# A change to a kernel

A Trainium2 kernel in Tile. Each change is traced through the code before it is run; then its result is given, and at the end why.

## The inputs

From the reference program:

~~~python
D_MODEL = 2048
BATCH = 1
SEQ = 512
DEPTH = 1
CTX_LEN = 256
GRID_W = 64
N_MIXERS = 2
N_HEADS = 16
HEAD_DIM = D_MODEL // N_HEADS
WIN_ROWS = 8
WIN_COLS = 16
Q_COLS = 16
K_COLS = Q_COLS + WIN_COLS
POOL_WINDOWS = (2, 4, 8, 16)
N_POOL_GROUPS = len(POOL_WINDOWS)
POOL_GROUP = D_MODEL // N_POOL_GROUPS
D_FF = -(-8 * D_MODEL // (3 * 256)) * 256
N_ADA = 6
LN_EPS = 1e-5
DN_ALPHA = (2 * DEPTH) ** 0.25
DN_BETA = (8 * DEPTH) ** -0.25
N_NA_LAYERS = len([i for i in range(DEPTH) if i % N_MIXERS == 0])
N_POOL_LAYERS = DEPTH - N_NA_LAYERS
kernel_name = "hybrid_natten_pool_deepnorm_dit"
_drawn_inputs = setup_inputs
def setup_inputs(seed: int = 0) -> dict:
    key = jax.random.key(seed)
    ks = jax.random.split(key, 20)
    f32 = jnp.float32
    def nrm(k, shape, s):
        return jax.random.normal(k, shape, f32) * s
    v_scale = jnp.concatenate([jnp.ones((2 * D_MODEL,), f32), jnp.full((D_MODEL,), DN_BETA, f32)])
    return {
        "x": nrm(ks[0], (BATCH, SEQ, D_MODEL), 1.0),
        "c": nrm(ks[1], (BATCH, D_MODEL), 1.0),
        "ctx": nrm(ks[2], (BATCH, CTX_LEN, D_MODEL), 1.0),
        "c_ctx": nrm(ks[3], (D_MODEL,), 1.0),
        "ada_w": nrm(ks[4], (DEPTH, D_MODEL, N_ADA * D_MODEL), 0.5 * D_MODEL ** -0.5),
        "ada_b": nrm(ks[5], (DEPTH, N_ADA * D_MODEL), 0.02),
        "ln_mix_g": 1.0 + nrm(ks[6], (DEPTH, D_MODEL), 0.02),
        "ln_mix_b": nrm(ks[7], (DEPTH, D_MODEL), 0.02),
        "ln_ffn_g": 1.0 + nrm(ks[8], (DEPTH, D_MODEL), 0.02),
        "ln_ffn_b": nrm(ks[9], (DEPTH, D_MODEL), 0.02),
        "na_w_qkv": nrm(ks[10], (N_NA_LAYERS, D_MODEL, 3 * D_MODEL), D_MODEL ** -0.5) * v_scale,
        "na_w_o": nrm(ks[11], (N_NA_LAYERS, D_MODEL, D_MODEL), DN_BETA * D_MODEL ** -0.5),
        "na_rpb": nrm(ks[12], (N_NA_LAYERS, N_HEADS, 2 * WIN_ROWS - 1, 2 * WIN_COLS - 1), 0.1),
        "pool_w": nrm(ks[13], (N_POOL_LAYERS, N_POOL_GROUPS, POOL_GROUP, POOL_GROUP), DN_BETA * POOL_GROUP ** -0.5),
        "pool_scale": 1.0 + nrm(ks[14], (N_POOL_LAYERS, D_MODEL), 0.05),
        "ffn_w_in": nrm(ks[15], (DEPTH, D_MODEL, 2 * D_FF), D_MODEL ** -0.5),
        "ffn_w_out": nrm(ks[16], (DEPTH, D_FF, D_MODEL), DN_BETA * D_FF ** -0.5),
    }
def setup_inputs(seed=0):
    import zlib
    import numpy as np
    out = dict(_drawn_inputs(seed))
    spreads = {}
    factors = {'ctx': 7.255,
     'c_ctx': 3.069,
     'ada_b': 6.55,
     'ln_mix_g': 2.779,
     'ln_mix_b': 2.808,
     'ln_ffn_g': 23.764,
     'ln_ffn_b': 22.959,
     'na_rpb': 200.0}
    for name, (base, spread) in spreads.items():
        noise = np.random.default_rng([zlib.crc32(name.encode()), seed]).standard_normal(out[name].shape)
        drawn = base * np.exp(spread * noise) if base else spread * noise
        out[name] = __import__('jax').numpy.asarray(drawn.astype(out[name].dtype))
    for name, factor in factors.items():
        out[name] = (out[name] * factor).astype(out[name].dtype)
    return out
~~~

## The kernel

This version passes the check below. Parts that the changes do not touch are left out, as marked.

~~~python
from contextlib import ExitStack
import numpy as np
import concourse.bass as bass
import concourse.tile as tile
from concourse import mybir
from concourse.masks import make_identity
F32 = mybir.dt.float32
F32R = mybir.dt.float32r
AF = mybir.ActivationFunctionType
ALU = mybir.AluOpType
AX = mybir.AxisListType
PSUM = bass.MemoryType.PSUM
DRAM = bass.MemoryType.DRAM
P = 128
D = 2048
KT = D // P
T = 512
# ... lines 18 to 23 left out
ALPHA = 2.0 ** 0.25
# ... lines 25 to 27 left out
RP = 48
RPLEN = 15 * RP + 16
U = 1024
HT = T // 2
F0 = 3
PARTS = ((0, 8), (8, 7), (15, 7))
RAWBUFS = {"wraw": None, "r11": 2, "r22": 2, "r21": 1, "r12": 1}
GROUPS = {0: (0, 1), 1: (0, 1, 2), 2: (1, 2, 3), 3: (2, 3)}
MOFF = {0: (384, 256), 1: (0, 384), 2: (0, 384), 3: (640, 256)}
def build(tc, ins, out):
    nc = tc.nc
    with ExitStack() as top:
        base = top.enter_context(tc.tile_pool(name="base", bufs=1))
        wp = top.enter_context(tc.tile_pool(name="wp", bufs=3))
        dp = top.enter_context(tc.tile_pool(name="dp", bufs=1, space=DRAM))
        psp = top.enter_context(tc.tile_pool(name="psp", bufs=1, space=PSUM))
        def bank(i, name):
            return psp.tile([P, T], F32, tag=f"b{i}", name=name)
        turn = {"mm": 0, "all": 0}
# ... lines 47 to 49 left out
        def any_bank(name):
            turn["all"] += 1
            return bank((turn["all"] - 1) % 8, name)
        act_hi = [None] * KT
        act_lo = [None] * KT
        ablk = [None] * 4
        def new_act(k, n):
            if k % 4 == 0:
                ablk[k // 4] = base.tile([P, 4, 2, T], F32R, tag=f"a{k // 4}", name=f"a{k // 4}_{n}")
            act_hi[k], act_lo[k] = (ablk[k // 4][:, k % 4, i] for i in range(2))
            return act_hi[k], act_lo[k]
        def split(hi, lo, src):
            nc.scalar.copy(hi, src)
            nc.vector.tensor_tensor(out=lo, in0=src, in1=hi.bitcast(F32), op=ALU.subtract)
        def mm(ps, a, b, start, stop):
            nc.tensor.matmul(ps, a, b, start=start, stop=stop, skip_group_check=True)
        def mm3(ps, ah, al, bh, bl, start, stop):
            mm(ps, ah, bh, start, False)
            mm(ps, ah, bl, False, False)
            mm(ps, al, bh, False, stop)
        rp = [None]
        rtags = [["wraw"], 0]
        def raw_tile(name, tag=None):
            if tag is None:
                tag = rtags[0][rtags[1] % len(rtags[0])]
                rtags[1] += 1
            return rp[0].tile([P, U], F32, tag=tag, name=f"wr_{name}", bufs=RAWBUFS.get(tag))
        def pieces(raw, name, n=U):
            hi = wp.tile([P, U], F32R, tag="whi", name=f"wh_{name}")
# ... lines 79 to 81 left out
        def unit(src, name, n=U):
            raw = raw_tile(name)
            nc.sync.dma_start(raw[:, :n], src)
            return pieces(raw, name, n)
# ... lines 86 to 95 left out
        ones = base.tile([P, P], F32, name="ones")
        nc.gpsimd.memset(ones, 1.0 / D)
        eps_t = base.tile([P, 1], F32, name="eps_t")
        nc.gpsimd.memset(eps_t, EPS)
        eps_sq = base.tile([P, 1], F32, name="eps_sq")
# ... lines 101 to 126 left out
        with ExitStack() as ph1:
# ... lines 128 to 131 left out
                return [pa.tile([P, T], F32R, tag=f"q{i}", name=f"q{h}_{i}", bufs=2) for i in "hl"]
            def new_k(h):
                return [pa.tile([P, T + C], F32R, tag=f"k{i}", name=f"k{h}_{i}", bufs=2) for i in "hl"]
            def new_v(hp):
                return [[pa.tile([P, 2 * P], F32R, tag=f"v{t}{i}", name=f"v{hp}_{t}{i}") for i in "hl"]
                        for t in range(6)]
# ... lines 138 to 191 left out
            with tc.tile_pool(name="p0", bufs=6) as p0:
# ... lines 193 to 218 left out
            def attn(h, q, k, v):
# ... lines 220 to 275 left out
                def pvm(i):
                    t = order[i]
                    th, tl, o, n = st["t", i]
                    if i == 0:
                        st["o"] = bank(7, f"o{h}")
                    mm3(st["o"][:, o:o + n], v[t][0][:, vs], v[t][1][:, vs], th[:, :n], tl[:, :n], i == 0, i == 5)
                def step(i):
                    if i < 6:
                        trans(i)
# ... lines 285 to 297 stand in the diff
                pend.extend(steps)
                rate[0], rate[1] = len(pend) / points, 0.0
            def pop():
# ... lines 301 to 359 left out
            for hp in range(1, NH // 2):
# ... lines 361 to 366 left out
                for i in range(2):
                    h = hp * 2 + i
                    q, k = new_q(h), new_k(h)
                    q_block(h, q)
                    ada_more(1)
                    k_block(h, k)
# ... lines 373 to 379 stand in the diff
                orw = orws[h // 2][:, h % 2 * T:h % 2 * T + T]
                nc.sync.dma_start(orw, oT[h])
                split(*new_act(h, "o"), orw)
            def wo_half(n, ps, u, hl=None, ks=range(8)):
                hi, lo = hl or unit(ins["w_o"][n, :, u * U:(u + 1) * U], f"o{n}_{u}")
                for kk in ks:
                    kt = u * 8 + kk
                    s_ = slice(kk * P, (kk + 1) * P)
                    mm3(ps, hi[:, s_], lo[:, s_], act_hi[kt], act_lo[kt], kt == 0, kt == KT - 1)
                    if kk % 2:
                        pop()
                return hi, lo
# ... lines 392 to 394 left out
            ys = [mm_bank(f"y{n}") for n in range(3)]
            for n in range(3):
                wo_half(n, ys[n], 0)
                if n == 0:
                    for h in range(8, NH - 1):
                        o_load(h)
            u1 = [wo_half(n, ys[n], 1, None, range(7)) for n in range(3)]
# ... lines 402 to 407 stand in the diff
            rp[0] = ph2.enter_context(tc.tile_pool(name="p2r", bufs=1))
            rtags[:] = [["r11", "r22", "r21", "r12"], 0]
            cst = p2.tile([P, 64], F32, name="cst")
            g1c, sh2, sc2p, g2c = (ada[:, 16 * i:16 * i + 16] for i in range(4))
            mg, mb, fg, fb = (pv[:, 64 + 16 * i:80 + 16 * i] for i in range(4))
            ag, ab, gg, gb = (cst[:, 16 * i:16 * i + 16] for i in range(4))
            nc.vector.tensor_scalar_mul(ag, mg, ALPHA)
            nc.vector.tensor_scalar_mul(ab, mb, ALPHA)
            nc.vector.tensor_tensor(out=gg, in0=mg, in1=sc2p, op=ALU.mult)
            nc.vector.tensor_tensor(out=gb, in0=mb, in1=sc2p, op=ALU.mult)
            nc.vector.tensor_tensor(out=gb, in0=gb, in1=sh2, op=ALU.add)
# ... lines 419 to 512 stand in the diff
                    if tag[0] == "a":
                        self.cuts = [(0, h, base.tile([P, 8, 2, HT], F32R, tag=tag, name=f"{s}_{name}"))]
                    else:
                        self.cuts = [(0, 7, px.tile([P, 7, 2, HT], F32R, tag=tag, name=f"{s}_{name}"))]
                        if h == 8:
                            self.cuts.append((7, 8, px.tile([P, 1, 2, HT], F32R, tag=f"{tag}k", name=f"{s}k_{name}")))
                def __call__(self, k, i):
                    for k0, k1, t in self.cuts:
                        if k < k1:
                            return t[:, k - k0, i]
                def fill(self, a, b, src):
# ... lines 524 to 533 stand in the diff
                if f % 2 == 0:
                    hid[q] = [cu_new(2 * q % 8 + i, f"h{q}_{i}").rearrange("p (c t) -> p c t", t=HT) for i in range(2)]
                return hid[q][0][:, f % 2 * 2:f % 2 * 2 + 2].rearrange("p c t -> p (c t)")
            def h_done(f):
# ... lines 538 to 544 left out
                for n, src in (("B11", b[:, 0]), ("B21", b[:, 2]), ("B22", b[:, 3]), ("T3", t[:, 0]), ("T2", t[:, 1]),
                               ("T1", t[:, 2]), ("T4", t[:, 3])):
                    nc.gpsimd.dma_start(setD[n][q], src)
            def glu(f, pg, pu):
                sg = h_tile(f)
# ... lines 550 to 619 stand in the diff
                def sub(self, out, a, b, op=ALU.subtract):
                    n = self.h * P
                    nc.vector.tensor_tensor(out=self.r[out][:, :n], in0=self.r[a][:, :n], in1=self.r[b][:, :n], op=op)
                def prep(self, p):
                    if p == "P4":
                        self.sub("21", "11", "21")
                    src = {"P1": "11", "P4": "22", "P7": "21", "P2": "12", "P6": "22", "P3": "12", "P5": "11"}[p]
# ... lines 627 to 633 left out
                def mul(self, p, mid=None):
# ... lines 635 to 647 left out
                def post(self, p):
                    b0, b1, b2 = self.ps
# ... lines 650 to 656 left out
                    elif p == "P5":
                        e = self.e
                        nc.vector.tensor_tensor(out=e[:, 0:2], in0=b1.rearrange("p (c t) -> p c t", t=HT),
                                                in1=e[:, 2:3].broadcast_to([P, 2, HT]), op=ALU.add)
                        nc.vector.tensor_tensor(out=e[:, 2], in0=b1[:, HA], in1=e[:, 1], op=ALU.add)
# ... lines 662 to 738 stand in the diff
                def square(self, n, cs):
                    sq = raw_tile(f"sqe{n}{cs.start}", "r11")[:, :HT]
                    nc.scalar.activation(sq, self.tile(n, cs), AF.Square)
# ... lines 742 to 753 stand in the diff
                    mm(ps[:, HA], ones, self.tile(n, cs), False, True)
# ... lines 755 to 767 stand in the diff
                def pair2(self, ap):
                    return ap.rearrange("p (n t) -> p n t", n=1).broadcast_to([P, 2, HT])
                def centre_pe(self, cs):
                    nmu = self.st[cs.start][3]
# ... lines 772 to 783 left out
                def recip(self, cs):
                    nc.vector.reciprocal(self.st[cs.start][2], self.st[cs.start][1])
                def apply(self, j, cs):
                    rs = self.st[cs.start][2]
                    src = self.two(j, cs)
                    if j in PEJ:
                        src = self.st[cs.start, j].rearrange("p (n t) -> p n t", n=2)
# ... lines 791 to 795 left out
                def mul(self, p):
                    Pair.mul(self, p, self.mid if p == "P5" else None)
                def mid(self):
                    self.sums0(HA)
                    self.sums1(1, HA, self.sqa)
                    self.var(HA)
# ... lines 802 to 808 stand in the diff
                    elif p == "P4":
                        self.acc(1, 0, b2[:, HB])
# ... lines 811 to 823 stand in the diff
                        self.acc(1, 1, b0[:, HB])
                        self.acc(0, 1, b0[:, HB])
                    elif p == "P5":
                        self.acc(1, 1, b1[:, HA])
# ... lines 828 to 841 stand in the diff
                        self.apply(j, HA)
                    self.var(HB)
                    for j in sb[3:]:
                        self.centre(j, HA)
# ... lines 846 to 850 left out
                    for j in sb[:3]:
                        self.centre(j, HB)
                        self.apply(j, HB)
                    for j in PEJ:
                        self.apply(j, HB)
# ... lines 856 to 867 stand in the diff
                    self.f0, self.h = PARTS[part]
                    self.cuts = ((0, 4), (4, self.h))
                def load(self):
                    self.z = {}
                    for i, p in enumerate(ORDER):
                        x = MOVES[p]
                        for c, (k0, k1) in enumerate(self.cuts):
                            t = cu_new((2 * i + c) % 8, f"z{self.part}_{x}{c}")[:, :(k1 - k0) * HT]
                            nc.sync.dma_start(k256(t), setD[x][self.f0 + k0:self.f0 + k1].rearrange("k p t -> p k t"))
                            self.z[x, c] = t
                        yield p
                def after(self, p):
# ... lines 880 to 886 stand in the diff
            pairs = [p for st in stages for p in st]
            ends = {}
            at = 0
# ... lines 890 to 924 stand in the diff
    for j, (off, n) in ((1, MOFF[1]), (0, MOFF[0]), (3, MOFF[3])):
        c = j * BAND + q
        ws = np.clip(c - 8, 0, COLS - 16)
        for d, g in enumerate(GROUPS[j]):
# ... lines 929 to 932 left out
def _lay(inp):
# ... lines 934 to 958 left out
    order = [2 * f + i for f0, h in PARTS for i in range(2) for f in range(f0, f0 + h)]
# ... lines 960 to 964 left out
    return r
def kernel(**inputs):
# ... lines 967 to 973 stand in the diff
    with tile.TileContext(nc) as tc:
        build(tc, aps, out)
# ... lines 976 to 979 left out
~~~

## The check

Each version is built for the chip and then run in the instruction-level simulator with its race detector on. The run must end, and the outputs must be finite and agree with the reference within bounds. A version can fail by a data race, a semaphore race, a deadlock, NaN or inf, wrong values, a read of memory that it has not written, or a refusal by the build. The simulator fills memory that was never written with NaN and refuses most reads of bytes that still belong to an earlier tile. Tile gives a tile its slot at its first write; tiles of one tag take their slots in the order in which the code first writes them, while other ready work may be reordered; a deadlock over slots is found when the kernel is built.

## Change 1, to the kernel above

~~~diff
--- before.py
+++ after.py
@@ -285,13 +285,15 @@
                     if i > 0:
                         pvm(i - 1)
                     if i == 6 and h == NH - 1:
-                        split(*new_act(h, "o"), st["o"])
+                        nc.vector.tensor_copy(orws[h // 2][:, T:], st["o"])
+                        split(*new_act(h, "o"), orws[h // 2][:, T:])
                     elif i == 6:
                         ob = stage(f"ob{h}")
                         nc.vector.tensor_copy(ob, st["o"])
                         nc.gpsimd.dma_start(oT[h], ob)
                 return ([lambda j=j: score(j) for j in range(NB)]
                         + [lambda i=i: step(i) for i in range(7)])
+            orws = {}
             pend = []
             rate = [0.0, 0.0]
             def enqueue(steps, points):
@@ -373,7 +375,6 @@
                     ada_more(2)
                     flush()
                     enqueue(attn(h, q, k, v), 16 if i == 0 else 24)
-            orws = {}
             def o_load(h):
                 if h % 2 == 0:
                     orws[h // 2] = cu_tile(h // 2, F32, f"orw{h // 2}")
@@ -402,6 +403,9 @@
             flush()
             for n in range(3):
                 wo_half(n, ys[n], 1, u1[n], [7])
+            ys.append(bank(3, "y3"))
+            for u in range(2):
+                wo_half(3, ys[3], u)
             ada_more(64)
         with ExitStack() as ph2:
             p2 = ph2.enter_context(tc.tile_pool(name="p2", bufs=1))
@@ -419,94 +423,46 @@
             HA, HB, FULL = slice(0, HT), slice(HT, T), slice(0, T)
             def y_tile(shape, name):
                 return p2.tile(shape, F32, tag="y", name=name, bufs=2)
-            def sqrt_set(name):
-                d = p2.tile([P, 1], F32, tag="sqd", name=name)
-                nc.scalar.activation(d, eps_t, AF.Sqrt)
-            class Norm:
-                def __init__(self, name, temps, sq):
+            class Rows:
+                def __init__(self, name, pool, tags):
                     self.n = name
-                    self.a1, self.a2, self.sh, self.mu, self.rs = temps
-                    self.sq = sq
-                def add(self, n, u, cs=FULL, eng=None):
-                    eng = eng or nc.vector
-                    if n == 0:
+                    self.sh = pool.tile([P, 1, T], F32, tag=tags[0], name=f"sh{name}")
+                    self.a1, self.a2 = (pool.tile([P, T], F32, tag=t, name=f"{t}{name}") for t in tags[1:])
+                def shift(self, y):
+                    yn = y.rearrange("p (n t) -> p n t", n=2)
+                    nc.vector.tensor_tensor(out=yn, in0=yn, in1=self.sh.broadcast_to([P, 2, T]), op=ALU.subtract)
+                def add(self, j, y, dma):
+                    if j == 0:
                         ps = any_bank(f"s{self.n}")
-                        mm(ps, ones, u, True, True)
-                        nc.scalar.mul(self.sh, ps, float(KT))
-                    uc, a1, a2 = u[:, cs], self.a1[:, cs], self.a2[:, cs]
-                    nc.vector.tensor_tensor(out=uc, in0=uc, in1=self.sh[:, cs], op=ALU.subtract)
-                    if n == 0:
-                        nc.vector.tensor_copy(a1, uc)
-                        nc.scalar.activation(a2, uc, AF.Square)
-                        return
-                    sq = self.sq(f"sq{self.n}{n}_{cs.start}")[:, cs]
-                    nc.scalar.activation(sq, uc, AF.Square)
-                    if n < KT - 1:
-                        nc.vector.tensor_tensor(out=a1, in0=a1, in1=uc, op=ALU.add)
-                        eng.tensor_tensor(out=a2, in0=a2, in1=sq, op=ALU.add)
-                        return
-                    ps = any_bank(f"m{self.n}{cs.start}")
-                    mm(ps[:, HA], ones, a1, True, False)
-                    mm(ps[:, HA], ones, uc, False, True)
-                    mm(ps[:, HB], ones, a2, True, False)
-                    mm(ps[:, HB], ones, sq, False, True)
-                    m, e = ps[:, HA], ps[:, HB]
-                    mu, rs = self.mu[:, cs], self.rs[:, cs]
-                    t = self.sq(f"vt{self.n}{cs.start}")[:, cs]
-                    nc.scalar.activation(t, m, AF.Square)
-                    nc.vector.tensor_copy(mu, m)
-                    nc.vector.tensor_tensor(out=t, in0=e, in1=t, op=ALU.subtract)
-                    nc.vector.tensor_scalar_max(t, t, 0.0)
-                    nc.scalar.activation(t, t, AF.Sqrt, bias=eps_t)
-                    nc.vector.reciprocal(rs, t)
-                def apply(self, u, cs, eng):
-                    eng.tensor_tensor(out=u[:, cs], in0=u[:, cs], in1=self.mu[:, cs], op=ALU.subtract)
-                    eng.tensor_tensor(out=u[:, cs], in0=u[:, cs], in1=self.rs[:, cs], op=ALU.mult)
+                        mm(ps, ones, y[:, :T], True, True)
+                        nc.scalar.mul(self.sh[:, 0], ps, float(KT))
+                    self.shift(y)
+                    sq = y_tile([P, 2 * T], f"sq{self.n}{j}")
+                    nc.scalar.activation(sq, y, AF.Square)
+                    for a, src in ((self.a1, y), (self.a2, sq)):
+                        b = (src[:, :T], src[:, T:])
+                        if j == 0:
+                            nc.vector.tensor_tensor(out=a, in0=b[0], in1=b[1], op=ALU.add)
+                        else:
+                            for i in range(2):
+                                if dma:
+                                    nc.gpsimd.dma_start(a, b[i], accum_op=ALU.add)
+                                else:
+                                    nc.vector.tensor_tensor(out=a, in0=a, in1=b[i], op=ALU.add)
             cu = {}
             def cu_new(j, name):
                 cu[j] = cu_tile(j, F32, name)
                 return cu[j]
-            us = []
-            for j in range(KT // 2):
-                t = cu_new(j, f"u{j}")
-                us += [t[:, :T], t[:, T:]]
-            turn["all"] = 3
+            turn["all"] = 4
             xacc = dp.tile([KT, P, T], F32, name="xacc")
             setD = {x: dp.tile([FT // 2, P, HT], F32, name=f"set{x}")
                     for x in ("B11", "B21", "B22", "T3", "T2", "T1", "T4")}
-            mr = y_tile([P, 2, T], "mr")
+            px = ph2.enter_context(tc.tile_pool(name="px", bufs=1))
             pln = ExitStack()
             pl = pln.enter_context(tc.tile_pool(name="pl", bufs=1))
-            ln1 = Norm("A", [pl.tile([P, T], F32, name=f"lnA{i}") for i in range(3)] + [mr[:, 0], mr[:, 1]],
-                       lambda name: pl.tile([P, T], F32, tag="sq", name=name, bufs=2))
-            def wo_evac(n, ps, cs=FULL):
-                if cs.start == 0:
-                    nc.sync.dma_start(us[n], ins["xT"][n])
-                    nc.scalar.mul(us[n], us[n], ALPHA)
-                u = us[n][:, cs]
-                nc.vector.scalar_tensor_tensor(out=u, in0=ps, scalar=g1c[:, n:n + 1], in1=u,
-                                               op0=ALU.mult, op1=ALU.add)
-                ln1.add(n, us[n], cs)
-            for n in range(KT - 1):
-                if n < 3:
-                    ps = ys[n]
-                else:
-                    ps = any_bank(f"y{n}")
-                    wo_half(n, ps, 0)
-                    wo_half(n, ps, 1)
-                wo_evac(n, ps)
-            sqrt_set("sqA")
-            hl = [unit(ins["w_o"][KT - 1, :, u * U:(u + 1) * U], f"o{KT - 1}_{u}") for u in range(2)]
-            for cs in (HA, HB):
-                ps = any_bank(f"y{KT - 1}_{cs.start}")[:, HA]
-                for kt in range(KT):
-                    hi, lo = hl[kt // 8]
-                    s_ = slice(kt % 8 * P, kt % 8 * P + P)
-                    mm3(ps, hi[:, s_], lo[:, s_], act_hi[kt][:, cs], act_lo[kt][:, cs], kt == 0, kt == KT - 1)
-                wo_evac(KT - 1, ps, cs)
-            pln.close()
-            px = ph2.enter_context(tc.tile_pool(name="px", bufs=1))
             STAG = {"B11": "a0", "B21": "a1", "T2": "a2", "T4": "a3", "T3": "x0", "B22": "x1", "T1": "x2"}
+            def k256(ap):
+                return ap.rearrange("p (k t) -> p k t", t=HT)
             class Set:
                 def __init__(self, s, name, h=8):
                     tag = STAG[s]
@@ -524,10 +480,12 @@
                     for k0, k1, t in self.cuts:
                         lo, hi = max(a, k0), min(b, k1)
                         if lo < hi:
-                            split(t[:, lo - k0:hi - k0, 0], t[:, lo - k0:hi - k0, 1],
-                                  k256(src)[:, lo - a:hi - a])
-            def k256(ap):
-                return ap.rearrange("p (k t) -> p k t", t=HT)
+                            split(t[:, lo - k0:hi - k0, 0], t[:, lo - k0:hi - k0, 1], src[:, lo - a:hi - a])
+            class OldSet:
+                def __init__(self, r, cs):
+                    self.cuts = [(4 * i, 4 * i + 4, t[:, :, :, cs]) for i, t in enumerate(oblk[2 * r:2 * r + 2])]
+                __call__, fill = Set.__call__, Set.fill
+            oblk = list(ablk)
             hid = {}
             def h_tile(f):
                 q = f // 2
@@ -550,70 +508,17 @@
                 nc.scalar.activation(sg, pg, AF.Silu)
                 nc.vector.tensor_tensor(out=sg, in0=pu, in1=sg, op=ALU.mult)
                 h_done(f)
-            sets = {s: Set(s, "x") for s in ("B11", "B21", "B22", "T3", "T2", "T1")}
-            sets["B12"] = Set("T4", "x12")
-            fps = [any_bank(f"f0_{i}") for i in range(2 * F0)]
-            w1, zs = {}, {}
-            def x1_half(i, k, cs):
-                u, b = us[k], 0 if cs.start == 0 else 1
-                ln1.apply(u, cs, nc.vector)
-                kk, r = k % 8, k // 8
-                if b == 0:
-                    rtags[:] = [["r21", "r12"], i]
-                    w1[k] = unit(ins["w1"][k], f"w1{k}", 2 * F0 * P)
-                    if r == 0:
-                        zs[kk] = rp[0].tile([P, 4, HT], F32, tag="r11", name=f"z{kk}", bufs=2)
-                z = zs[kk][:, 2 * r + b]
-                if b == 0:
-                    nc.vector.tensor_scalar(out=z, in0=u[:, cs], scalar1=gg[:, k:k + 1], scalar2=gb[:, k:k + 1],
-                                            op0=ALU.mult, op1=ALU.add)
-                else:
-                    nc.scalar.activation(z, u[:, cs], AF.Identity, scale=gg[:, k:k + 1], bias=gb[:, k:k + 1])
-                st = sets[f"B{r + 1}{b + 1}"]
-                split(st(kk, 0), st(kk, 1), z)
-                if b == 1:
-                    nc.scalar.activation(u, u, AF.Identity, scale=ag[:, k:k + 1], bias=ab[:, k:k + 1])
-                    nc.gpsimd.dma_start(xacc[k], u)
-                hi, lo = w1[k]
-                for c in range(2 * F0):
-                    s_ = slice(c * P, (c + 1) * P)
-                    mm3(fps[c][:, cs], hi[:, s_], lo[:, s_], st(kk, 0), st(kk, 1),
-                        i == 0 and b == 0, i == KT - 1)
-            def x1_sums(kk):
-                z = zs[kk]
-                for s, d, a, b, op in (("T3", 1, 3, 1, ALU.subtract), ("T2", 0, 1, 0, ALU.add),
-                                       ("T1", 3, 3, 0, ALU.subtract)):
-                    nc.vector.tensor_tensor(out=z[:, d], in0=z[:, a], in1=z[:, b], op=op)
-                    split(sets[s](kk, 0), sets[s](kk, 1), z[:, d])
-            t4 = []
-            def x1_t4(h):
-                ks = slice(4 * h, 4 * h + 4)
-                a, b = cu_new(h, f"t4a{h}"), cu_new(4 + h, f"t4b{h}")
-                for i, t in enumerate((a, b)):
-                    nc.vector.tensor_tensor(out=k256(t), in0=sets["B21"].cuts[0][2][:, ks, i].bitcast(F32),
-                                            in1=sets["T2"].cuts[0][2][:, ks, i].bitcast(F32), op=ALU.subtract)
-                nc.vector.tensor_tensor(out=a, in0=a, in1=b, op=ALU.add)
-                t4.append((ks, a))
-            kseq = [k + 8 * r for k in range(8) for r in range(2)]
-            x1_half(0, kseq[0], HA)
-            for i, k in enumerate(kseq):
-                if i + 1 < KT:
-                    x1_half(i + 1, kseq[i + 1], HA)
-                x1_half(i, k, HB)
-                if i % 2:
-                    x1_sums(i // 2)
-                if i == 11:
-                    x1_t4(0)
-            x1_t4(1)
             ORDER = ("P1", "P4", "P7", "P2", "P6", "P3", "P5")
             MOVES = {"P1": "B11", "P4": "T4", "P7": "T3", "P2": "B21", "P6": "T2", "P3": "B22", "P5": "T1"}
             class Pair:
                 order = ORDER
-                def __init__(self, name, srcs, h, evac):
-                    self.n, self.srcs, self.h, self.evac = name, srcs, h, evac
+                def __init__(self, name, srcs, h, evac, pre=None):
+                    self.n, self.srcs, self.h, self.evac, self.pre = name, srcs, h, evac, pre
                     self.w = {}
                 def load(self):
                     self.r = {}
+                    if self.pre:
+                        self.pre(self)
                     for b in ("11", "22", "21", "12"):
                         self.r[b] = raw_tile(f"{self.n}_{b}", f"r{b}")
                         nc.sync.dma_start(self.r[b][:, :self.h * P], self.srcs[b])
@@ -662,77 +567,16 @@
                         ew = e.rearrange("p c t -> p (c t)")[:, :T]
                         nc.vector.tensor_tensor(out=ew, in0=b2, in1=ew, op=ALU.add)
                         self.evac(self, 1, None, e)
-            def in_evac(f):
-                def evac(self, stage, c11, e):
-                    if stage == 0:
-                        self.sg = h_tile(f)
-                        nc.scalar.activation(self.sg[:, HA], c11, AF.Silu)
-                        return
-                    nc.scalar.activation(self.sg[:, HB], e[:, 0], AF.Silu)
-                    nc.vector.tensor_tensor(out=self.sg, in0=e[:, 1:3].rearrange("p c t -> p (c t)"), in1=self.sg,
-                                            op=ALU.mult)
-                    h_done(f)
-                return evac
-            def in_pair(f):
-                w = ins["w_in"]
-                return Pair(f"f{f}", {f"{i + 1}{j + 1}": w[i, f, :, j * U:(j + 1) * U]
-                                      for i in range(2) for j in range(2)}, 8, in_evac(f))
-            ln2 = {}
-            def ln2_shift(y):
-                yn = y.rearrange("p (n t) -> p n t", n=2)
-                nc.vector.tensor_tensor(out=yn, in0=yn, in1=ln2["sh"].broadcast_to([P, 2, T]), op=ALU.subtract)
-            def ln2_add(j):
-                y = cu[j]
-                if j == 0:
-                    ln2["sh"] = px.tile([P, 1, T], F32, tag="x0k", name="ln2sh")
-                    ln2["a1"], ln2["a2"] = (px.tile([P, T], F32, tag=f"x{i}k", name=f"ln2a{i}") for i in (1, 2))
-                    ps = any_bank("ln2s")
-                    mm(ps, ones, y[:, :T], True, True)
-                    nc.scalar.mul(ln2["sh"][:, 0], ps, float(KT))
-                ln2_shift(y)
-                sq = y_tile([P, 2 * T], f"sq{j}")
-                nc.scalar.activation(sq, y, AF.Square)
-                for a, src in ((ln2["a1"], y), (ln2["a2"], sq)):
-                    b = (src[:, :T], src[:, T:])
-                    if j == 0:
-                        nc.vector.tensor_tensor(out=a, in0=b[0], in1=b[1], op=ALU.add)
-                    else:
-                        for i in range(2):
-                            if j < KT // 2 - 2:
-                                nc.gpsimd.dma_start(a, b[i], accum_op=ALU.add)
-                            else:
-                                nc.vector.tensor_tensor(out=a, in0=a, in1=b[i], op=ALU.add)
-            def out_evac(part, j):
-                last = part == len(PARTS) - 1
-                def evac(self, stage, c11, e):
-                    g = [g2c[:, 2 * j + i:2 * j + i + 1] for i in range(2)]
-                    xa = xacc[2 * j:2 * j + 2].rearrange("n p t -> p n t")
-                    if stage == 0:
-                        self.y = cu_new(j, f"o{j}") if last else y_tile([P, 2 * T], f"y{part}_{j}")
-                        nc.scalar.activation(self.y[:, HA], c11, AF.Identity, scale=g[0])
-                        if last and j > 0:
-                            ln2_add(j - 1)
-                        return
-                    y = self.y
-                    yn = y.rearrange("p (n t) -> p n t", n=2)
-                    nc.scalar.activation(y[:, HB], e[:, 0], AF.Identity, scale=g[0])
-                    nc.scalar.activation(y[:, T:], e[:, 1:3].rearrange("p c t -> p (c t)"), AF.Identity, scale=g[1])
-                    if last:
-                        nc.gpsimd.dma_start(yn, xa, accum_op=ALU.add)
-                    else:
-                        nc.gpsimd.dma_start(xa, yn, accum_op=ALU.add)
-                return evac
             PEJ = (1, 3, 5)
             class EndPair(Pair):
                 order = ("P1", "P4", "P7", "P2", "P6", "P5", "P3")
-                def load(self):
-                    Pair.load(self)
-                    self.y = cu_new(KT // 2 - 1, "oend")
-                    nc.sync.dma_start(self.y.rearrange("p (n t) -> p n t", n=2), xacc[KT - 2:].rearrange("n p t -> p n t"))
+                def __init__(self, name, srcs, h, gate, fill, rows, prev, stat, fin):
+                    Pair.__init__(self, name, srcs, h, None, fill)
+                    self.gate, self.rows_of, self.prev, self.stat, self.fin = gate, rows, prev, stat, fin
                     self.st = {}
                 def acc(self, n, h, ps):
                     o = self.y[:, n * T + h * HT:n * T + (h + 1) * HT]
-                    nc.vector.scalar_tensor_tensor(out=o, in0=ps, scalar=g2c[:, KT - 2 + n:KT - 1 + n], in1=o,
+                    nc.vector.scalar_tensor_tensor(out=o, in0=ps, scalar=self.gate[:, KT - 2 + n:KT - 1 + n], in1=o,
                                                    op0=ALU.mult, op1=ALU.add)
                 def tile(self, n, cs):
                     return self.y[:, n * T + cs.start:n * T + cs.stop]
@@ -742,12 +586,12 @@
                     return sq
                 def fold(self, n, cs):
                     sq = self.square(n, cs)
-                    for a, src in ((ln2["a1"], self.tile(n, cs)), (ln2["a2"], sq)):
+                    for a, src in ((self.rows.a1, self.tile(n, cs)), (self.rows.a2, sq)):
                         nc.vector.tensor_tensor(out=a[:, cs], in0=a[:, cs], in1=src, op=ALU.add)
                 def sums0(self, cs):
                     ps = any_bank(f"m{cs.start}")
-                    mm(ps[:, HA], ones, ln2["a1"][:, cs], True, False)
-                    mm(ps[:, HB], ones, ln2["a2"][:, cs], False, False)
+                    mm(ps[:, HA], ones, self.rows.a1[:, cs], True, False)
+                    mm(ps[:, HB], ones, self.rows.a2[:, cs], False, False)
                     self.st[cs.start] = [ps]
                 def sums1(self, n, cs, sq):
                     ps = self.st[cs.start][0]
@@ -755,13 +599,13 @@
                     mm(ps[:, HB], ones, sq, False, True)
                 def var(self, cs):
                     ps = self.st[cs.start][0]
-                    r = raw_tile(f"st{cs.start}", "r22")
+                    r = self.stat(f"st{self.n}{cs.start}")
                     t, rs, nmu = r[:, 0:HT], r[:, HT:2 * HT], r[:, 2 * HT:3 * HT]
                     nc.scalar.activation(t, ps[:, HA], AF.Square)
                     nc.scalar.mul(nmu, ps[:, HA], -float(KT))
                     nc.vector.tensor_tensor(out=t, in0=ps[:, HB], in1=t, op=ALU.subtract)
                     nc.vector.tensor_scalar_max(t, t, 0.0)
-                    nc.scalar.activation(t, t, AF.Sqrt, bias=ln2["eps"])
+                    nc.scalar.activation(t, t, AF.Sqrt, bias=self.eps)
                     self.st[cs.start] += [t, rs, nmu]
                 def two(self, j, cs):
                     return cu[j].rearrange("p (n t) -> p n t", n=2)[:, :, cs]
@@ -802,7 +646,8 @@
                 def post(self, p):
                     b0, b1, b2 = self.ps
                     if p == "P1":
-                        ln2_shift(self.y)
+                        self.rows = self.rows_of()
+                        self.rows.shift(self.y)
                         self.acc(0, 1, b0[:, HA])
                         self.acc(1, 0, b0[:, HA])
                         self.acc(1, 1, b0[:, HA])
@@ -811,13 +656,12 @@
                     elif p == "P7":
                         self.acc(1, 0, b1[:, HB])
                         self.acc(1, 1, b1[:, HB])
-                        ln2_add(KT // 2 - 2)
+                        self.prev()
                     elif p == "P2":
                         self.acc(0, 0, b0[:, HA])
                         self.fold(0, HA)
-                        eps = p2.tile([P, 1], F32, tag="sqd", name="eps2")
-                        nc.scalar.activation(eps, eps_sq, AF.Sqrt)
-                        ln2["eps"] = eps
+                        self.eps = p2.tile([P, 1], F32, tag="sqd", name=f"eps{self.n}")
+                        nc.scalar.activation(self.eps, eps_sq, AF.Sqrt)
                     elif p == "P6":
                         self.acc(1, 0, b0[:, HB])
                         self.sqa = self.square(1, HA)
@@ -828,14 +672,13 @@
                         self.acc(0, 1, b1[:, HA])
                         self.fold(1, HB)
                     else:
-                        self.finish(b2[:, HA])
-                def finish(self, p3):
+                        self.sums0(HB)
+                        self.recip(HA)
+                        self.acc(0, 1, b2[:, HA])
+                        self.sums1(0, HB, self.square(0, HB))
+                        self.fin(self)
+                def finish(self):
                     sb = [j for j in range(KT // 2) if j not in PEJ]
-                    self.sums0(HB)
-                    self.recip(HA)
-                    self.acc(0, 1, p3)
-                    sq = self.square(0, HB)
-                    self.sums1(0, HB, sq)
                     self.centre_pe(HA)
                     for j in sb[:3]:
                         self.centre(j, HA)
@@ -856,12 +699,204 @@
                     for j in sb[3:]:
                         self.centre(j, HB)
                         self.apply(j, HB)
+            def run(items_of, ends, mid=None):
+                items = [(i, p) for i in range(len(items_of)) for p in items_of[i].order]
+                def prep(x):
+                    if x < len(items):
+                        i, p = items[x]
+                        items_of[i].prep(p)
+                items_of[0].load()
+                prep(0)
+                prep(1)
+                if mid:
+                    mid()
+                for x, (i, p) in enumerate(items):
+                    if p == "P4" and i + 1 < len(items_of):
+                        items_of[i + 1].load()
+                    if i in ends:
+                        if p == ORDER[0]:
+                            zload = ends[i].load()
+                            for _ in range(3):
+                                next(zload)
+                        else:
+                            next(zload, None)
+                    prep(x + 2)
+                    items_of[i].mul(p)
+                    items_of[i].post(p)
+                    if i in ends:
+                        ends[i].after(p)
+            sets = {"B11": OldSet(0, HA), "B21": OldSet(1, HA), "B22": OldSet(1, HB), "T1": OldSet(0, HB),
+                    "T4": Set("T3", "wo"), "T3": Set("B22", "wo"), "T2": Set("T1", "wo")}
+            zo = []
+            for q in range(4):
+                v = [orws[q + 4 * (i // 2)].rearrange("p (n t) -> p n t", n=2)[:, :, (HA, HB)[i % 2]] for i in range(4)]
+                for d, a, b, op in ((1, 3, 1, ALU.subtract), (0, 1, 0, ALU.add), (2, 2, 0, ALU.subtract),
+                                    (3, 3, 0, ALU.subtract)):
+                    nc.vector.tensor_tensor(out=v[d], in0=v[a], in1=v[b], op=op)
+                zo.append(v)
+                sets["T4"].fill(2 * q, 2 * q + 2, v[2])
+            for x, d in (("T3", 1), ("T2", 0), ("T1", 3)):
+                for q in range(4):
+                    sets[x].fill(2 * q, 2 * q + 2, zo[q][d])
+            n1 = Rows("A", pl, ("lnA0", "lnA1", "lnA2"))
+            def x_rows(j):
+                y = cu_new(j, f"u{j}")
+                nc.sync.dma_start(y.rearrange("p (n t) -> p n t", n=2), ins["xT"][2 * j:2 * j + 2].rearrange("n p t -> p n t"))
+                nc.scalar.mul(y, y, ALPHA)
+                return y
+            def gated(out, ps, n):
+                nc.vector.scalar_tensor_tensor(out=out, in0=ps, scalar=g1c[:, n:n + 1], in1=out, op0=ALU.mult,
+                                               op1=ALU.add)
+            for j in range(2):
+                y = x_rows(j)
+                for i in range(2):
+                    gated(y[:, i * T:(i + 1) * T], ys[2 * j + i], 2 * j + i)
+                n1.add(j, y, False)
+            def wo_evac(j):
+                def evac(self, stage, c11, e):
+                    y = self.y
+                    if stage == 0:
+                        gated(y[:, HA], c11, 2 * j)
+                        if j > 2:
+                            n1.add(j - 1, cu[j - 1], True)
+                        return
+                    gated(y[:, HB], e[:, 0], 2 * j)
+                    gated(y[:, T:], e[:, 1:3].rearrange("p c t -> p (c t)"), 2 * j + 1)
+                return evac
+            def wo_pair(j):
+                srcs = {f"{i + 1}{k + 1}": ins["w_o"][2 * j + i, :, k * U:(k + 1) * U] for i in range(2) for k in range(2)}
+                def pre(self):
+                    self.y = x_rows(j)
+                if j < KT // 2 - 1:
+                    return Pair(f"y{j}", srcs, 8, wo_evac(j), pre)
+                return EndPair(f"y{j}", srcs, 8, g1c, pre, lambda: n1, lambda: n1.add(j - 1, cu[j - 1], False),
+                               lambda name: y_tile([P, 2 * T], name), lambda self: None)
+            wop = [wo_pair(j) for j in range(2, KT // 2)]
+            run(wop, {})
+            ln1 = wop[-1]
+            ln1.var(HB)
+            ln1.recip(HB)
+            sets.update({s: Set(s, "x") for s in ("B11", "B21", "B22", "T3", "T2", "T1")})
+            sets["B12"] = Set("T4", "x12")
+            fps = [any_bank(f"f0_{i}") for i in range(2 * F0)]
+            w1, zs = {}, {}
+            useq = [(q, r) for q in range(4) for r in range(2)]
+            def x1_unit(i, cs):
+                q, r = useq[i]
+                b = 0 if cs.start == 0 else 1
+                y = cu[4 * r + q]
+                u = y.rearrange("p (n t) -> p n t", n=2)[:, :, cs]
+                m, rs = ln1.st[cs.start][0][:, HA], ln1.st[cs.start][2]
+                nc.vector.tensor_tensor(out=u, in0=u, in1=ln1.pair2(m), op=ALU.subtract)
+                nc.vector.tensor_tensor(out=u, in0=u, in1=ln1.pair2(rs), op=ALU.mult)
+                ks = [8 * r + 2 * q + n for n in range(2)]
+                if b == 0 and r == 0:
+                    zs[q] = [rp[0].tile([P, 2, 2, HT], F32, tag=("r22", "r11")[q % 2], name=f"z{q}_{c}", bufs=2)
+                             for c in range(2)]
+                z = zs[q][b][:, r]
+                for n, k in enumerate(ks):
+                    nc.scalar.activation(z[:, n], u[:, n], AF.Identity, scale=gg[:, k:k + 1], bias=gb[:, k:k + 1])
+                st = sets[f"B{r + 1}{b + 1}"]
+                st.fill(2 * q, 2 * q + 2, z)
+                if b == 1:
+                    for n, k in enumerate(ks):
+                        yn = y[:, n * T:(n + 1) * T]
+                        nc.scalar.activation(yn, yn, AF.Identity, scale=ag[:, k:k + 1], bias=ab[:, k:k + 1])
+                    nc.gpsimd.dma_start(xacc[ks[0]:ks[0] + 2].rearrange("n p t -> p n t"),
+                                        y.rearrange("p (n t) -> p n t", n=2))
+            def x1_mm(x, cs):
+                (q, r), n = useq[x // 2], x % 2
+                b = 0 if cs.start == 0 else 1
+                if b == 0:
+                    rtags[:] = [["r21", "r12"], x]
+                    k = 8 * r + 2 * q + n
+                    w1[x] = unit(ins["w1"][k], f"w1{k}", 2 * F0 * P)
+                hi, lo = w1[x]
+                st = sets[f"B{r + 1}{b + 1}"]
+                for c in range(2 * F0):
+                    s_ = slice(c * P, (c + 1) * P)
+                    mm3(fps[c][:, cs], hi[:, s_], lo[:, s_], st(2 * q + n, 0), st(2 * q + n, 1),
+                        x == 0 and b == 0, x == KT - 1)
+            def x1_sums(q):
+                z = [zs[q][i % 2][:, i // 2] for i in range(4)]
+                for s, d, a, b, op in (("T3", 1, 3, 1, ALU.subtract), ("T2", 0, 1, 0, ALU.add),
+                                       ("T1", 3, 3, 0, ALU.subtract)):
+                    nc.vector.tensor_tensor(out=z[d], in0=z[a], in1=z[b], op=op)
+                    sets[s].fill(2 * q, 2 * q + 2, z[d])
+            t4 = [None, None]
+            def x1_t4(q):
+                if q % 2 == 0:
+                    t4[q // 2] = cu_new(q // 2, f"t4{q // 2}")
+                o = k256(t4[q // 2])[:, q % 2 * 2:q % 2 * 2 + 2]
+                nc.vector.tensor_tensor(out=o, in0=zs[q][0][:, 1], in1=zs[q][0][:, 0], op=ALU.subtract)
+            for x in range(KT + 3):
+                if x < KT:
+                    if x % 2 == 0:
+                        x1_unit(x // 2, HA)
+                    x1_mm(x, HA)
+                if x >= 2 and x - 2 < KT:
+                    y = x - 2
+                    if y % 2 == 0:
+                        x1_unit(y // 2, HB)
+                        if y % 4 == 2:
+                            x1_sums(y // 4)
+                        elif y >= 4:
+                            x1_t4(y // 4 - 1)
+                    x1_mm(y, HB)
+            x1_t4(3)
+            pln.close()
+            def in_evac(f):
+                def evac(self, stage, c11, e):
+                    if stage == 0:
+                        self.sg = h_tile(f)
+                        nc.scalar.activation(self.sg[:, HA], c11, AF.Silu)
+                        return
+                    nc.scalar.activation(self.sg[:, HB], e[:, 0], AF.Silu)
+                    nc.vector.tensor_tensor(out=self.sg, in0=e[:, 1:3].rearrange("p c t -> p (c t)"), in1=self.sg,
+                                            op=ALU.mult)
+                    h_done(f)
+                return evac
+            def in_pair(f):
+                w = ins["w_in"]
+                return Pair(f"f{f}", {f"{i + 1}{j + 1}": w[i, f, :, j * U:(j + 1) * U]
+                                      for i in range(2) for j in range(2)}, 8, in_evac(f))
+            n2 = []
+            def out_evac(part, j):
+                last = part == len(PARTS) - 1
+                def evac(self, stage, c11, e):
+                    g = [g2c[:, 2 * j + i:2 * j + i + 1] for i in range(2)]
+                    xa = xacc[2 * j:2 * j + 2].rearrange("n p t -> p n t")
+                    if stage == 0:
+                        self.y = cu_new(j, f"o{j}") if last else y_tile([P, 2 * T], f"y{part}_{j}")
+                        nc.scalar.activation(self.y[:, HA], c11, AF.Identity, scale=g[0])
+                        if last and j > 0:
+                            if j == 1:
+                                n2.append(Rows("B", px, ("x0k", "x1k", "x2k")))
+                            n2[0].add(j - 1, cu[j - 1], j > 1)
+                        return
+                    y = self.y
+                    yn = y.rearrange("p (n t) -> p n t", n=2)
+                    nc.scalar.activation(y[:, HB], e[:, 0], AF.Identity, scale=g[0])
+                    nc.scalar.activation(y[:, T:], e[:, 1:3].rearrange("p c t -> p (c t)"), AF.Identity, scale=g[1])
+                    if last:
+                        nc.gpsimd.dma_start(yn, xa, accum_op=ALU.add)
+                    else:
+                        nc.gpsimd.dma_start(xa, yn, accum_op=ALU.add)
+                return evac
             def out_pair(part, j):
                 f0, h = PARTS[part]
                 w = ins["w_out"]
-                end = part == len(PARTS) - 1 and j == KT // 2 - 1
-                return (EndPair if end else Pair)(f"g{part}_{j}", {f"{i + 1}{k + 1}": w[2 * j + i, :, (2 * f0 + k * h) * P:(2 * f0 + (k + 1) * h) * P]
-                                             for i in range(2) for k in range(2)}, h, out_evac(part, j))
+                srcs = {f"{i + 1}{k + 1}": w[2 * j + i, :, (2 * f0 + k * h) * P:(2 * f0 + (k + 1) * h) * P]
+                        for i in range(2) for k in range(2)}
+                if part < len(PARTS) - 1 or j < KT // 2 - 1:
+                    return Pair(f"g{part}_{j}", srcs, h, out_evac(part, j))
+                def pre(self):
+                    self.y = cu_new(j, "oend")
+                    nc.sync.dma_start(self.y.rearrange("p (n t) -> p n t", n=2), xacc[2 * j:].rearrange("n p t -> p n t"))
+                def fin(self):
+                    self.finish()
+                return EndPair(f"g{part}_{j}", srcs, h, g2c, pre, lambda: n2[0],
+                               lambda: n2[0].add(j - 1, cu[j - 1], False), lambda name: raw_tile(name, "r22"), fin)
             class Sets:
                 def __init__(self, part):
                     self.part = part
@@ -880,7 +915,7 @@
                     x = MOVES[p]
                     st = Set(x, f"p{self.part}", self.h)
                     for c, (k0, k1) in enumerate(self.cuts):
-                        st.fill(k0, k1, self.z[x, c])
+                        st.fill(k0, k1, k256(self.z[x, c]))
                     sets[x] = st
             stages = [[in_pair(f) for f in range(F0, FT)]]
             stages += [[out_pair(part, j) for j in range(KT // 2)] for part in range(len(PARTS))]
@@ -890,35 +925,13 @@
             for part, st in enumerate(stages[:-1]):
                 at += len(st)
                 ends[at - 1] = Sets(part)
-            items = [(i, p) for i in range(len(pairs)) for p in pairs[i].order]
-            def prep(x):
-                if x < len(items):
-                    i, p = items[x]
-                    pairs[i].prep(p)
-            pairs[0].load()
-            prep(0)
-            prep(1)
-            sets["T4"] = Set("T4", "x")
-            for ks, a in t4:
-                sets["T4"].fill(ks.start, ks.stop, a)
-            for f in range(F0):
-                glu(f, fps[2 * f], fps[2 * f + 1])
-            for x, (i, p) in enumerate(items):
-                if p == "P4":
-                    if i + 1 < len(pairs):
-                        pairs[i + 1].load()
-                if i in ends:
-                    if p == ORDER[0]:
-                        zload = ends[i].load()
-                        for _ in range(3):
-                            next(zload)
-                    else:
-                        next(zload, None)
-                prep(x + 2)
-                pairs[i].mul(p)
-                pairs[i].post(p)
-                if i in ends:
-                    ends[i].after(p)
+            def first():
+                sets["T4"] = Set("T4", "x")
+                for i, t in enumerate(t4):
+                    sets["T4"].fill(4 * i, 4 * i + 4, k256(t))
+                for f in range(F0):
+                    glu(f, fps[2 * f], fps[2 * f + 1])
+            run(pairs, ends, first)
 def _mask():
     q = np.arange(P) % BAND
     m = np.full((P, 896), NEG, np.float32)
@@ -967,7 +980,7 @@
     import concourse.bacc as bacc
     from concourse.bass_utils import run_bass_kernel_spmd
     arrays = _lay(inputs)
-    nc = bacc.Bacc("TRN2", target_bir_lowering=False, num_devices=1)
+    nc = bacc.Bacc("TRN2", target_bir_lowering=False, num_devices=1, dynamic_dma_scratch_size=8192)
     aps = {k: nc.dram_tensor(k, v.shape, mybir.dt.from_np(v.dtype), kind="ExternalInput").ap()
            for k, v in arrays.items()}
     out = nc.dram_tensor("out", (KT, P, T), F32, kind="ExternalOutput").ap()
~~~

### Trace

1. The diff, in order.
 - Head 15: `st["o"]` is copied to `orws[7][:, T:]`, then split. `orws = {}` moves above `pend`.
 - Phase 1 end: `ys` gains bank 3 and two `wo_half(3, ...)` calls.
 - `Norm` becomes `Rows`; `mr` goes; `turn["all"]` becomes 4; `px` opens before `pl`.
 - `OldSet` views the old `a0`..`a3` tiles by `cs`; `Set.fill` takes a three-dimensional source.
 - `EndPair` takes gate, rows, prev, stat and fin; `Pair` takes `pre`; `run` holds the loop.
 - W_o rows 4 to 15 run as six pairs, `j` = 2..7.
 - x1 works on two-row units, with `zs` in tags `r22`/`r11` and `t4` in cu tags 0 and 1.
 - DMA scratch is set to 8192.

2. Does `orws[7]` exist when head 15 finishes? `o_load(14)` creates it, in the `n == 0` trip after the first `wo_half`. That `wo_half` gives 4 pops, head 15 was queued for 24 points, and step 6 is its last item. The remaining halves and `flush()` drain it. The copy fills columns 512..1023 and `o_load(14)` fills 0..511. All of `orws[7]` is written before phase 2 reads it.

3. Bank 3 for `y3`. `ys` keeps three `mm_bank` tiles and `y3` takes tag `b3`. The head-15 output is split before `flush()` ends, so act 15 exists. `ada_more(64)` follows while `y3` is unread, and `y3` is read only with `g1c`. If `ada_more` took bank 3, a slot cycle would arise. Its lines are left out, so this stays open. In phase 2 the first `any_bank` gives bank 4, clear of banks 0 to 3.

4. The W_o moving sets. For `q` = 0, `v` = orws[0] HA, orws[0] HB, orws[4] HA, orws[4] HB, that is B11, B12, B21, B22. The ops run: v1 = B22−B12 (T3); v0 = T3+B11 (T2); v2 = B21−T2 (T4); v3 = B22−T2 = B12−B11 (T1). These are the same formulas as in `x1_sums` and T4. `fill(2q, 2q+2, ...)` takes [P,2,256] sources; for `q` = 3 in T4, T3 and T2 it covers k = 6, 7, which belongs to the first cut of 7 and the k cut: lo=6, hi=7 gives source index 0:1, then 7:8 gives 1:2. Correct.

5. T1 lands in `OldSet(0, HB)`, over the old B12. Who still reads B12? Only `ys[0..3]` matmuls, earlier in program order, on tracked tiles. `MOVES` names no B12. `B11`, `B21` and `B22` views take the other column halves and blocks 2, 3. They are untouched.

6. Reuse of cu tags. `x_rows(0)` writes cu tag 0 after every `zo` read of `orws[0]`; `x_rows(7)` comes in `EndPair` load. All eight `cu` rows stay until x1. Gating: rows 0..3 from `ys`, rows 4..13 by `wo_evac`, rows 14, 15 by `acc`. In `wo_evac` c11 goes to HA of row 2j, `e[:,0]` to HB, `e[:,1:3]` to the next row. That is the layout `out_evac` uses.

7. Statistics. `add` runs for 0, 1, then 2..5 from pairs `j` = 3..6 at stage 0, and 6 from `prev()` at P7. Row pair 7 is shifted at P1, then folded: (0,HA) P2, (1,HA) in `mid`, (1,HB) at P5, (0,HB) at P3. Every row counts once and every row is shifted once, so the mean removed in `x1_unit` is the mean of the shifted values. `fin` is empty for W_o; `ln1.var(HB)` and `recip(HB)` follow, after `sums1(0, HB, ...)`. HA had `var` in `mid` and `recip` at P3.

8. Where do the x1 statistics live? `rs` is in two `y` tiles, HA and HB, filling the tag's two slots. The last `sq` tile (j = 6) came at P7, before `var(HA)`; the next `y` tile is in the first output stage, after x1. No slot cycle.

9. The mean is read from PSUM throughout x1 while `fps` takes six banks. Could an `fps` bank be one of the mean banks? That would hold up the fps matmuls until the last read of the mean. `sums0(HA)` runs inside P5's `mul` and `sums0(HB)` in P3's `post`. Does a pair bank fall between them? P3 ends in `b2[:, HA]`, and b2 already carries P4 in its HB half, b0 carries P1, b1 P7. So the pair's three exist before P5, as far as the printed reads tell. Then mean banks are n, n+1 and fps n+2..n+7 modulo 8: all distinct. With three per pair, n = 5+18 = 23, giving banks 7 and 0, and fps 1..6.

10. Operands of the mean subtract: `in0` is SBUF, `in1` a PSUM broadcast, output SBUF. One tensor input from PSUM is what the Trainium skill's PSUM page allows the Vector engine.

11. `zs` slots, two per tag. `zs[0]` is in r22, written at x = 0 and x = 2; its last read, `x1_t4(0)`, is at y = 4, x = 6. `zs[2]` first writes r22 at x = 8. `zs[1]` last read is y = 8, x = 10; `zs[3]` writes at x = 12. The last trip: y = 14 does `x1_sums(3)`, then `x1_t4(3)` after the loop. Each tile is 4×256 = 1024 words, equal to `U`. T4 = zs[q][0][:,1] − zs[q][0][:,0] is B21 − T2, after the sums of that q.

12. `t4[0]` takes cu tag 0 at x = 6; cu[0] had its last use, the `xacc` store, at x = 2. `t4[1]` takes cu tag 1 at x = 14; cu[1] ended at x = 6. In `first`, both are split into T4 before `glu(0)` and `glu(1)` write cu tags 0 and 1. B12's set holds tag a3 until its x1 matmuls finish; T4 comes after. No cycle.

13. The x1 accumulation: start is at x = 0, HA only; HB of the same bank starts without start. By the PSUM page, cleared bits make the first HB write overwrite. `x1_mm(0, HA)` precedes `x1_mm(0, HB)` by two trips. `w1[x]` hi/lo must live two trips: x, x+1, x+2 give three live pairs, and `wp` has 3 buffers. The HB use of `w1[y]` comes in trip y+2 after `w1[y+2]` is made; `w1[y+3]` comes later. It fits exactly.

14. Space: `px` now overlaps `pl`, whose three tags are 3×2048 = 6144 bytes. The scratch setting drops from the 16 KiB the skill's SBUF page gives to 8 KiB, freeing 8192. Growth is covered.

15. `EndPair` at the end: `sums0(HB)`, `recip(HA)`, `acc`, `sums1` moved into `post`, then `finish`. The order is unchanged. `self.eps` uses tag `sqd` twice, the first one last read in `ln1.var(HB)`. The gpsimd accumulates into `a1`/`a2` keep tracked order.

16. Weighing: no printed line gives a fault. The riskiest access is the PSUM mean held across x1, closed by the bank count in step 9; the `wp` depth in step 13 is exact. What remains is the bank used in the unprinted `ada_more` and the extra rounding of the seven-product W_o. The forecast is a pass.

Verdict before the run: it passes the check (chance of passing: 77 in 100).

### Result

The version passed the check. It also gave the right result on a Trainium2 chip.

## Why change 1 passed

A near version deadlocked:

~~~text
DeadlockException: Deadlock detected!
Tile wr_w13_11273 (needed by I-11274, InstDMACopy from kernel.py::84) is waiting for a slot of tag 'r12' of pool 'p2r' (bufs=1); all of that tag's slots are held by wr_w19_11174.
Tile wh_w19_11176 (needed by I-11178, InstTensorCopy from kernel.py::62) is waiting for a slot of tag 'whi' of pool 'wp' (bufs=3); all of that tag's slots are held by wh_w10_11114, wh_w11_11120, wh_w18_11170.
Tile wr_w110_11377 (needed by I-11378, InstDMACopy from kernel.py::84) is waiting for a slot of tag 'r21' of pool 'p2r' (bufs=1); all of that tag's slots are held by wr_w12_11267.
[cut]
~~~

From that version to this one (the hunks that bear on the fault; one other is left out):

~~~diff
--- before.py
+++ after.py
@@ -789,11 +791,7 @@
                 nc.vector.tensor_tensor(out=u, in0=u, in1=ln1.pair2(rs), op=ALU.mult)
                 ks = [8 * r + 2 * q + n for n in range(2)]
-                if b == 0:
-                    for k in ks:
-                        rtags[:] = [["r21", "r12"], k]
-                        w1[k] = unit(ins["w1"][k], f"w1{k}", 2 * F0 * P)
-                    if r == 0:
-                        zs[q] = [rp[0].tile([P, 2, 2, HT], F32, tag=("r22", "r11")[q % 2], name=f"z{q}_{c}", bufs=2)
-                                 for c in range(2)]
+                if b == 0 and r == 0:
+                    zs[q] = [rp[0].tile([P, 2, 2, HT], F32, tag=("r22", "r11")[q % 2], name=f"z{q}_{c}", bufs=2)
+                             for c in range(2)]
                 z = zs[q][b][:, r]
                 for n, k in enumerate(ks):
@@ -807,10 +805,17 @@
                     nc.gpsimd.dma_start(xacc[ks[0]:ks[0] + 2].rearrange("n p t -> p n t"),
                                         y.rearrange("p (n t) -> p n t", n=2))
-                for n, k in enumerate(ks):
-                    hi, lo = w1[k]
-                    for c in range(2 * F0):
-                        s_ = slice(c * P, (c + 1) * P)
-                        mm3(fps[c][:, cs], hi[:, s_], lo[:, s_], st(2 * q + n, 0), st(2 * q + n, 1),
-                            i == 0 and b == 0 and n == 0, i == KT // 2 - 1 and n == 1)
+            def x1_mm(x, cs):
+                (q, r), n = useq[x // 2], x % 2
+                b = 0 if cs.start == 0 else 1
+                if b == 0:
+                    rtags[:] = [["r21", "r12"], x]
+                    k = 8 * r + 2 * q + n
+                    w1[x] = unit(ins["w1"][k], f"w1{k}", 2 * F0 * P)
+                hi, lo = w1[x]
+                st = sets[f"B{r + 1}{b + 1}"]
+                for c in range(2 * F0):
+                    s_ = slice(c * P, (c + 1) * P)
+                    mm3(fps[c][:, cs], hi[:, s_], lo[:, s_], st(2 * q + n, 0), st(2 * q + n, 1),
+                        x == 0 and b == 0, x == KT - 1)
             def x1_sums(q):
                 z = [zs[q][i % 2][:, i // 2] for i in range(4)]
@@ -825,14 +830,18 @@
                 o = k256(t4[q // 2])[:, q % 2 * 2:q % 2 * 2 + 2]
                 nc.vector.tensor_tensor(out=o, in0=zs[q][0][:, 1], in1=zs[q][0][:, 0], op=ALU.subtract)
-            useq = [(q, r) for q in range(4) for r in range(2)]
-            x1_unit(0, *useq[0], HA)
-            for i, (q, r) in enumerate(useq):
-                if i + 1 < len(useq):
-                    x1_unit(i + 1, *useq[i + 1], HA)
-                x1_unit(i, q, r, HB)
-                if r:
-                    x1_sums(q)
-                if i >= 2 and i % 2 == 0:
-                    x1_t4(q - 1)
+            for x in range(KT + 3):
+                if x < KT:
+                    if x % 2 == 0:
+                        x1_unit(x // 2, HA)
+                    x1_mm(x, HA)
+                if x >= 2 and x - 2 < KT:
+                    y = x - 2
+                    if y % 2 == 0:
+                        x1_unit(y // 2, HB)
+                        if y % 4 == 2:
+                            x1_sums(y // 4)
+                        elif y >= 4:
+                            x1_t4(y // 4 - 1)
+                    x1_mm(y, HB)
             x1_t4(3)
             pln.close()
~~~

The tightest place is the x1 weights in `whi`, with `bufs=3`.

In the near version, `x1_unit(..., HA)` made both weights of a unit, and the loop called `x1_unit(i + 1, *useq[i + 1], HA)` before `x1_unit(i, q, r, HB)`. Unit 0 holds k = 0, 1 and unit 1 adds k = 8, 9. That makes four, while the HB matmuls of k = 0 and 1 still lie ahead in the tensor order. The message shows exactly this: `wh_w19_11176` waits, and the slots are held by `wh_w10_11114`, `wh_w11_11120` and `wh_w18_11170`. The waits on `r12` and `r21` fit as consequences: the raw tile of k = 9 holds `r12` and cannot be drained, and the raw tile of k = 2 holds `r21`, since its `whi` tile comes after that of k = 9.

Here `x1_mm(x, HA)` makes one weight, and the same trip ends with `x1_mm(y, HB)`, y = x - 2. Live at once are x - 2, x - 1 and x, which is three. `w1[x + 1]` comes after the last read of `w1[x - 2]`, so a slot returns first. At x = 3 the order is k = 9 made, then k = 1 released by y = 1.

The deciding rule is the slot rule of the builder with the code's `bufs=3`; the message confirms it. The lines making the second half's tile in `pieces` are left out.

The trace in hindsight. The forecast was right. Step 13 decided it: three live weights against three buffers. Step 11 has two false phrases. "written at x = 0 and x = 2" omits x = 4, where unit 1's HB half and `x1_sums(0)` write `zs[0]`; the last read at x = 6 stands. "The last trip: y = 14" is wrong: y = 14 falls at x = 16, y = 15 at x = 17, and x = 18 is empty. The slot finding survives both. Step 9's bank count, 5 + 18 = 23, recounts correctly, but rests on left-out lines of `Pair.mul`. Step 3's doubt about `ada_more` and step 16's about rounding are settled by the pass: neither failed the check.

To carry over. When a loop makes weights for a coming unit before the previous unit's second half has read its own, count the live tiles at that point against the tag's `bufs`, and check that the oldest one's last read precedes the next first write.
